# A change to a kernel

A Trainium2 kernel in Tile. Each change is traced through the code before it is run; then its result is given, and at the end why.

## The reference

~~~python
import jax, jax.numpy as jnp
from jax import lax
import numpy as np
D_MODEL = 1024
BATCH = 1
SEQ = 512
DEPTH = 1
CHUNK = 64
DN_HEADS = 8
DN_HEAD_DIM = 128
DN_WIDTH = DN_HEADS * DN_HEAD_DIM
DN_CONV = 4
CM_WIDTH = D_MODEL
CM_KERNEL = 31
N_BRANCH = 2
FFN_HIDDEN = -(-8 * D_MODEL // (3 * 256)) * 256
EPS = 1e-6
SPLITS = (DN_WIDTH, 2 * DN_WIDTH, 3 * DN_WIDTH, 4 * DN_WIDTH,
          4 * DN_WIDTH + DN_HEADS, 4 * DN_WIDTH + 2 * DN_HEADS,
          4 * DN_WIDTH + 2 * DN_HEADS + 2 * CM_WIDTH)
IN_COLS = 4 * DN_WIDTH + 2 * DN_HEADS + 2 * CM_WIDTH + N_BRANCH * D_MODEL
kernel_name = "hybrid_gdn_conformer_gated_block"
def rmsnorm(x, w):
    x32 = x.astype(jnp.float32)
    y = x32 * lax.rsqrt(jnp.mean(x32 * x32, axis=-1, keepdims=True) + EPS)
    return y.astype(x.dtype) * w
def layernorm(x, w, b):
    x32 = x.astype(jnp.float32)
    mu = jnp.mean(x32, axis=-1, keepdims=True)
    xc = x32 - mu
    y = xc * lax.rsqrt(jnp.mean(xc * xc, axis=-1, keepdims=True) + EPS)
    return y.astype(x.dtype) * w + b
def l2norm(x):
    return x * lax.rsqrt(jnp.sum(x * x, axis=-1, keepdims=True) + EPS)
def causal_depthwise_conv(x, w):
    K = w.shape[0]
    return lax.conv_general_dilated(
        x, w[:, None, :], window_strides=(1,), padding=[(K - 1, 0)],
        dimension_numbers=("NWC", "WIO", "NWC"), feature_group_count=x.shape[-1])
def gated_delta_rule_chunked(q, k, v, g, beta):
    q, k, v, g, beta = (t.astype(jnp.float32) for t in (q, k, v, g, beta))
    B, T, H, DK = q.shape
    DV = v.shape[-1]
    N = T // CHUNK
    chunk = lambda t: jnp.moveaxis(t.reshape(B, N, CHUNK, H, *t.shape[3:]), 3, 2)
    q = chunk(q) * (DK ** -0.5)
    k, v, g, beta = chunk(k), chunk(v), chunk(g), chunk(beta)
    gc = jnp.cumsum(g, axis=-1)
    idx = jnp.arange(CHUNK)
    tril = idx[:, None] >= idx[None, :]
    strict = idx[:, None] > idx[None, :]
    decay = jnp.exp(jnp.where(tril, gc[..., :, None] - gc[..., None, :], -jnp.inf))
    kk = jnp.einsum("bnhid,bnhjd->bnhij", k, k)
    m_low = jnp.where(strict, beta[..., :, None] * kk * decay, 0.0)
    t_mat = m_low + jnp.eye(CHUNK, dtype=jnp.float32)
    rhs = jnp.concatenate([v * beta[..., None], k * (beta * jnp.exp(gc))[..., None]], axis=-1)
    sol = lax.linalg.triangular_solve(t_mat, rhs, left_side=True, lower=True, unit_diagonal=True)
    u, w = sol[..., :DV], sol[..., DV:]
    attn = jnp.einsum("bnhid,bnhjd->bnhij", q, k) * decay
    q_dec = q * jnp.exp(gc)[..., None]
    g_last = gc[..., -1]
    k_dec = k * jnp.exp(g_last[..., None] - gc)[..., None]
    xs = tuple(jnp.moveaxis(t, 1, 0) for t in (u, w, attn, q_dec, k_dec, jnp.exp(g_last)))
    def step(S, xs_c):
        u_c, w_c, a_c, qd_c, kd_c, el_c = xs_c
        v_new = u_c - jnp.einsum("bhcd,bhde->bhce", w_c, S)
        o_c = jnp.einsum("bhcd,bhde->bhce", qd_c, S) + jnp.einsum("bhij,bhje->bhie", a_c, v_new)
        S = S * el_c[..., None, None] + jnp.einsum("bhcd,bhce->bhde", kd_c, v_new)
        return S, o_c
    S0 = jnp.zeros((B, H, DK, DV), jnp.float32)
    _, o = lax.scan(step, S0, xs)
    o = jnp.moveaxis(o, 0, 1)
    return jnp.moveaxis(o, 2, 3).reshape(B, T, H, DV)
def setup_inputs(seed: int = 0) -> dict:
    key = jax.random.key(seed)
    ks = jax.random.split(key, 24)
    L = DEPTH
    nrm = lambda k, shape, fan_in: jax.random.normal(k, shape, jnp.float32) * (fan_in ** -0.5)
    gain = lambda k, shape: 1.0 + 0.02 * jax.random.normal(k, shape, jnp.float32)
    small = lambda k, shape: 0.01 * jax.random.normal(k, shape, jnp.float32)
    dt = jnp.exp(jax.random.uniform(ks[7], (L, DN_HEADS), jnp.float32, np.log(1e-3), np.log(1e-1)))
    return {
        "x": jax.random.normal(ks[0], (BATCH, SEQ, D_MODEL), jnp.float32),
        "norm1_w": gain(ks[1], (L, D_MODEL)),
        "w_in": nrm(ks[2], (L, D_MODEL, IN_COLS), D_MODEL),
        "b_glu": small(ks[3], (L, 2 * CM_WIDTH)),
        "b_gates": small(ks[4], (L, N_BRANCH * D_MODEL)),
        "dn_conv_w": nrm(ks[5], (L, DN_CONV, 3 * DN_WIDTH), DN_CONV),
        "dn_A_log": jnp.log(jax.random.uniform(ks[6], (L, DN_HEADS), jnp.float32, 1.0, 16.0)),
        "dn_dt_bias": dt + jnp.log(-jnp.expm1(-dt)),
        "dn_norm_w": gain(ks[8], (L, DN_HEAD_DIM)),
        "dn_w_o": nrm(ks[9], (L, DN_WIDTH, D_MODEL), DN_WIDTH),
        "cm_dw_w": nrm(ks[10], (L, CM_KERNEL, CM_WIDTH), CM_KERNEL),
        "cm_dw_b": small(ks[11], (L, CM_WIDTH)),
        "cm_ln_w": gain(ks[12], (L, CM_WIDTH)),
        "cm_ln_b": small(ks[13], (L, CM_WIDTH)),
        "cm_w_pw2": nrm(ks[14], (L, CM_WIDTH, D_MODEL), CM_WIDTH),
        "cm_b_pw2": small(ks[15], (L, D_MODEL)),
        "w_out": nrm(ks[16], (L, D_MODEL, D_MODEL), D_MODEL),
        "norm2_w": gain(ks[17], (L, D_MODEL)),
        "ffn_w_gate_up": nrm(ks[18], (L, D_MODEL, 2 * FFN_HIDDEN), D_MODEL),
        "ffn_w_down": nrm(ks[19], (L, FFN_HIDDEN, D_MODEL), FFN_HIDDEN),
        "norm_f_w": gain(ks[20], (D_MODEL,)),
    }
def reference(x, norm1_w, w_in, b_glu, b_gates, dn_conv_w, dn_A_log, dn_dt_bias, dn_norm_w,
              dn_w_o, cm_dw_w, cm_dw_b, cm_ln_w, cm_ln_b, cm_w_pw2, cm_b_pw2, w_out,
              norm2_w, ffn_w_gate_up, ffn_w_down, norm_f_w):
    B, T, _ = x.shape
    for l in range(DEPTH):
        h = rmsnorm(x, norm1_w[l])
        proj = h @ w_in[l]
        q, k, v, z, b_raw, a_raw, glu, gates = jnp.split(proj, SPLITS, axis=-1)
        qkv = jax.nn.silu(causal_depthwise_conv(jnp.concatenate([q, k, v], axis=-1), dn_conv_w[l]))
        q, k, v = (t.reshape(B, T, DN_HEADS, DN_HEAD_DIM) for t in jnp.split(qkv, 3, axis=-1))
        q, k = l2norm(q.astype(jnp.float32)), l2norm(k.astype(jnp.float32))
        beta = jax.nn.sigmoid(b_raw.astype(jnp.float32))
        g = -jnp.exp(dn_A_log[l].astype(jnp.float32)) * jax.nn.softplus(
            a_raw.astype(jnp.float32) + dn_dt_bias[l].astype(jnp.float32))
        o = gated_delta_rule_chunked(q, k, v, g, beta).astype(x.dtype)
        o = rmsnorm(o, dn_norm_w[l]) * jax.nn.silu(z.reshape(B, T, DN_HEADS, DN_HEAD_DIM))
        out_a = o.reshape(B, T, DN_WIDTH) @ dn_w_o[l]
        ga, gb = jnp.split(glu + b_glu[l], 2, axis=-1)
        c = ga * jax.nn.sigmoid(gb)
        c = causal_depthwise_conv(c, cm_dw_w[l]) + cm_dw_b[l]
        c = jax.nn.silu(layernorm(c, cm_ln_w[l], cm_ln_b[l]))
        out_b = c @ cm_w_pw2[l] + cm_b_pw2[l]
        gate_a, gate_b = jnp.split(jax.nn.sigmoid(gates + b_gates[l]), 2, axis=-1)
        x = x + (gate_a * out_a + gate_b * out_b) @ w_out[l]
        h2 = rmsnorm(x, norm2_w[l])
        f_gate, f_up = jnp.split(h2 @ ffn_w_gate_up[l], 2, axis=-1)
        x = x + (jax.nn.silu(f_gate) * f_up) @ ffn_w_down[l]
    return rmsnorm(x, norm_f_w)
_drawn_inputs = setup_inputs
def setup_inputs(seed=0):
    import zlib
    import numpy as np
    out = dict(_drawn_inputs(seed))
    spreads = {}
    factors = {'norm1_w': 3.893,
     'b_glu': 62.169,
     'b_gates': 23.287,
     'dn_norm_w': 33.151,
     'cm_dw_b': 44.884,
     'cm_ln_w': 57.648,
     'cm_ln_b': 200.0,
     'cm_b_pw2': 185.964,
     'norm2_w': 12.751,
     'norm_f_w': 25.656}
    for name, (base, spread) in spreads.items():
        noise = np.random.default_rng([zlib.crc32(name.encode()), seed]).standard_normal(out[name].shape)
        drawn = base * np.exp(spread * noise) if base else spread * noise
        out[name] = __import__('jax').numpy.asarray(drawn.astype(out[name].dtype))
    for name, factor in factors.items():
        out[name] = (out[name] * factor).astype(out[name].dtype)
    return out
~~~

## The kernel

This version passes the check below. Parts that the changes do not touch are left out, as marked.

~~~python
from contextlib import ExitStack, contextmanager, nullcontext
import concourse.bass as bass
from concourse import mybir
from concourse._compat import with_exitstack
F32 = mybir.dt.float32
F32R = mybir.dt.float32r
I32 = mybir.dt.int32
AF = mybir.ActivationFunctionType
ALU = mybir.AluOpType
PSUM = bass.MemoryType.PSUM
DRAM = bass.MemoryType.DRAM
P = 128
T = 512
NT = 4
D = 1024
KD = 8
H = 8
FF = 22
OFF = 1600
PAD = 416
PAD3 = 368
START = 84
ROUND = 40
EPS = 1e-6
@with_exitstack
def block_kernel(ctx, tc, a):
    nc = tc.nc
    V, S, G, PE = nc.vector, nc.scalar, nc.gpsimd, nc.tensor
    small = ctx.enter_context(tc.tile_pool(name="small", bufs=1))
    wp = ctx.enter_context(tc.tile_pool(name="wp", bufs=3))
    pas = ctx.enter_context(ExitStack())
    pa_ = pas.enter_context(tc.tile_pool(name="pA", bufs=1))
    keep = ctx.enter_context(ExitStack())
    kp = keep.enter_context(tc.tile_pool(name="keep", bufs=1))
    base = ctx.enter_context(tc.tile_pool(name="base", bufs=1, side="right"))
    hps = ctx.enter_context(ExitStack())
    hp = hps.enter_context(tc.tile_pool(name="hp", bufs=1, side="right"))
    dram = ctx.enter_context(tc.tile_pool(name="scr", bufs=2, space=DRAM))
    base.tile([P, PAD3], F32, name="pad")
    cst = base.tile([P, 7 * P + 18], F32, name="cst")
# ... lines 41 to 43 left out
    vec = small.tile([P, 90], F32, name="vec")
# ... lines 45 to 47 left out
    rowp = small.tile([P, 2, H], F32, name="rowp")
    c4w = small.tile([P, 24, 4], F32, name="c4w")
    c31w = small.tile([P, KD, 31], F32, name="c31w")
    half = small.tile([P, 1], F32, name="half")
    V.memset(half, -0.5)
    half4 = small.tile([P, NT], F32, name="half4")
    V.memset(half4, -0.5)
    root4 = base.tile([P, NT], F32, name="root4")
    V.memset(root4, 0.5)
    one = small.tile([P, 1], F32, name="one")
    V.memset(one, 1.0)
    epsc = base.tile([P, 1], F32, name="epsc")
    V.memset(epsc, EPS)
    hh = hp.tile([P, KD, T], F32R, name="hh")
    hl = hp.tile([P, KD, T], F32R, name="hl")
    hhk, hlk = ([t[:, k, :] for k in range(KD)] for t in (hh, hl))
    mark = {}
    def marked(b, kind="drain"):
        mark[b.ins.engine, kind] = b.ins
        return b
    @contextmanager
    def behind(only=None):
        with ExitStack() as st:
            for i in list(mark.values()):
                if only is None or i.engine == only:
                    st.enter_context(tc.issue_after(i))
            yield
    loads = []
    def unit(ap, pool=None):
        aps = ap if isinstance(ap, tuple) else (ap,)
        n = T * len(aps) if isinstance(ap, tuple) else 1024
        raw, hi, lo = ((pool or wp).tile([P, n if pool else 1024], t, name=x)[:, 0:n]
                       for t, x in ((F32, "raw"), (F32R, "whi"), (F32R, "wlo")))
        for i, p in enumerate(aps):
            loads.append(nc.sync.dma_start(raw[:, i * T:(i + 1) * T] if len(aps) > 1 else raw, p))
        marked(S.activation(hi, raw, AF.Copy), "unit")
        marked(V.tensor_tensor(out=lo, in0=raw, in1=hi.bitcast(F32), op=ALU.subtract), "unit")
        return hi, lo
    def split3(ps, wt, xh, xl, first, last, mv=False):
        wh, wl = wt
        terms = ((wh, xh), (wh, xl), (wl, xh))
        for i, (w, m) in enumerate(terms):
            l, r = (m, w) if mv else (w, m)
            marked(PE.matmul(ps, l, r, start=first and i == 0, stop=last and i == 2))
    def col_tile(ps, ap, xh, xl):
        hi, lo = unit(ap)
        for k in range(KD):
            s = slice(k * P, (k + 1) * P)
            split3(ps, (hi[:, s], lo[:, s]), xh[k], xl[k], k == 0, k == KD - 1)
    psm = ctx.enter_context(tc.tile_pool(name="psm", bufs=3, space=PSUM))
    wbt, bat, swt, mrt = (kp.tile([P, T], F32, name="cv", bufs=KD) for _ in range(4))
    wbs = kp.tile([P, T], F32R, name="cv", bufs=KD)
    cv = [kp.tile([P, T], F32, name="cv", bufs=KD) for _ in range(KD)]
    tp = keep.enter_context(tc.tile_pool(name="tp", bufs=2))
    ph1 = ctx.enter_context(ExitStack())
    psg = ph1.enter_context(tc.tile_pool(name="psg", bufs=2, space=PSUM))
    psb = ph1.enter_context(tc.tile_pool(name="psb", bufs=1, space=PSUM))
    pst = ph1.enter_context(tc.tile_pool(name="pst", bufs=1, space=PSUM))
    psc = ph1.enter_context(tc.tile_pool(name="psc", bufs=1, space=PSUM))
    cs = []
    FK, F0 = FF // 2, 2
    sums = {n: dram.tile([FF - F0, P, T], F32, name=n, bufs=1) for n in ("s1", "s2", "s3", "s4")}
    gu = {n: a["wgu"][r * FF + F0:(r + 1) * FF][:, :, c * T:(c + 1) * T]
          for n, r, c in (("A11", 0, 0), ("A12", 0, 1), ("A21", 1, 0), ("A22", 1, 1))}
    def begin(n, m, i):
        with tc.issue_after(loads[-1].ins):
            nc.sync.dma_start(sums[n][2 * i:2 * i + 2], gu[m][2 * i:2 * i + 2])
    def plus(n, m, i, behind_):
        with tc.issue_after(behind_.ins):
            nc.gpsimd.dma_start(sums[n][5 * i:5 * i + 5], gu[m][5 * i:5 * i + 5] if m in gu else sums[m][5 * i:5 * i + 5],
                                accum_op=ALU.add, max_dma_last_dim=2048)
    mrow = dram.tile([H, NT, P], F32, name="mrow", bufs=1)
    with tc.tile_pool(name="st", bufs=2) as st:
        st.tile([P, PAD], F32, name="pad", bufs=1)
        uh = st.tile([P, KD, T], F32R, name="uh", bufs=1)
        ul = st.tile([P, KD, T], F32R, name="ul", bufs=1)
        xt = st.tile([P, KD, T], F32, name="xt", bufs=1)
        wb = wbt[:, 0:P].rearrange("p (k c) -> p k c", k=KD)
        early = [[p.tile([P, 1024], dt, name=n, **kw) for dt, n in ((F32, "raw"), (F32R, "whi"), (F32R, "wlo"))]
                 for p, kw in ((wp, {}), (wp, {}), (st, {}), (st, {}))]
        nc.sync.dma_start(vec, a["vec"])
        nc.scalar.dma_start(ident, a["cst"][:, 0:P])
        def load(u, q):
            s = slice(256 * q, 256 * q + 256)
            nc.sync.dma_start(early[u][0][:, s], a["win"][(40, 32, 41, 33)[u]][:, s])
        for q in range(4):
            nc.sync.dma_start(xt[:, 2 * q, :], a["xt"][2 * q])
            load(0, q)
            nc.sync.dma_start(xt[:, 2 * q + 1, :], a["xt"][2 * q + 1])
            if q == 0:
                nc.sync.dma_start(wb, a["wba"])
            for u in (1, 2):
                load(u, q)
        xtok = pa_.tile([P, NT, D], F32, name="A")
# ... lines 142 to 155 left out
        bps = psg.tile([P, T], F32, name="g")
        eps_ = [p.tile([P, T], F32, name=n) for p, n in ((psm, "mm"), (psm, "mm"), (psm, "mm"), (psb, "b"))]
# ... lines 158 to 172 left out
        ss = st.tile([P, 2, NT], F32, name="rms_ss", bufs=1)
# ... lines 174 to 176 left out
        G.tensor_tensor(out=ss[:, 1], in0=ss[:, 0], in1=half4, op=ALU.pow)
        ps = psg.tile([P, 4, P], F32, name="g")
        for n in range(NT):
            PE.matmul(ps[:, n, :], ss[:, 1, n:n + 1].broadcast_to([P, P]), ident, start=True, stop=True)
        rsb = st.tile([P, T], F32, name="rsb", bufs=1)
# ... lines 182 to 188 left out
        def glu0(i):
            sg = tp.tile([P, T], F32, name="sg")
            V.tensor_tensor(out=sg, in0=eps_[2 * i], in1=rsb, op=ALU.mult)
            S.activation(sg, sg, AF.Sigmoid, bias=b_glu[:, 8 + i:9 + i])
            c = tp.tile([P, T + 30], F32, name="c", bufs=3)
            V.memset(c[:, 0:30], 0.0)
            V.tensor_tensor(out=c[:, 30:], in0=eps_[2 * i + 1], in1=rsb, op=ALU.mult)
            V.scalar_tensor_tensor(out=c[:, 30:], in0=c[:, 30:], scalar=b_glu[:, i:i + 1], in1=sg,
                                   op0=ALU.add, op1=ALU.mult)
            cs.append(c)
# ... lines 199 to 208 left out
        bap = psg.tile([P, 4, P], F32, name="g")
# ... lines 210 to 215 left out
        sm = base.tile([P, 7, NT, H], F32, name="sm")
# ... lines 217 to 239 left out
    gp = ph1.enter_context(tc.tile_pool(name="gp", bufs=1))
    Y = gp.tile([P, NT, P], F32, name="Y")
    Q1 = gp.tile([P, NT, 64], F32, name="Q1")
    Q2 = gp.tile([P, NT, 64], F32, name="Q2")
    X = gp.tile([P, NT, 64], F32, name="X")
    Xd = gp.tile([P, NT, 64], F32, name="Xd")
    Yd = gp.tile([P, NT, 32], F32, name="Yd")
    Yl = gp.tile([P, NT, 64], F32, name="Yl")
    Ye = gp.tile([P, NT, P], F32, name="Ye")
    for t in (X, Y, Q1, Q2, Xd, Yd, Yl, Ye):
        G.memset(t, 0.0)
    def proj(j):
        ps = psm.tile([P, T], F32, name="mm")
        hi, lo = unit(a["win"][j])
        for k in range(KD):
            s = slice(k * P, (k + 1) * P)
            if k:
                yield
            split3(ps, (hi[:, s], lo[:, s]), hh[:, k, :], hl[:, k, :], k == 0, k == KD - 1)
        return ps
    def conv4(j, name):
        ps = yield from proj(j)
        acc = tp.tile([P, T], F32, name="acc4")
        S.activation(acc, ps, AF.Copy, scale=c4w[:, j, 3:4])
        for k in (2, 1, 0):
            s = 3 - k
            marked(V.scalar_tensor_tensor(out=acc[:, s:], in0=ps[:, :T - s], scalar=c4w[:, j, k:k + 1],
                                          in1=acc[:, s:], op0=ALU.mult, op1=ALU.add))
        o = gp.tile([P, NT, P], F32, name=name, bufs=1 if name == "vT" else 3)
        marked(S.activation(o.rearrange("p n t -> p (n t)"), acc, AF.Silu))
        yield
        return o
    zall = pa_.tile([P, H, T], F32, name="A")
    junk = tp.tile([P, T], F32, name="pa", bufs=1)
    def tok(src, pool, tag):
        ps = pool.tile([P, 4, P], F32, name=tag)
        for n in range(NT):
            PE.transpose(ps[:, n, :], src[:, n, :], ident)
        return ps
    def decay(h):
        DT = gp.tile([P, NT, P], F32, name="DT", bufs=2)
        nc.sync.dma_start(DT.rearrange("p n t -> p (n t)"),
                          mrow[h].rearrange("n t -> (n t)").partition_broadcast(P))
        G.tensor_tensor(out=DT, in0=DT, in1=neg.rearrange("p (a t) -> p a t", a=1).broadcast_to([P, NT, P]),
                        op=ALU.add)
        for n in range(NT):
            S.activation(DT[:, n, :], DT[:, n, :], AF.Exp, bias=nmc[:, n, h:h + 1])
        return DT
    def front(h, kT, DT):
        sq = junk[:, 0:P]
        ss = gp.tile([P, 8, NT], F32, name="ss", bufs=5)
# ... lines 291 to 293 left out
        kd = gp.tile([P, 3, P], F32, name="kd", bufs=3)
        for n in range(3):
            S.activation(kd[:, n, :], ps[:, n, :], AF.Copy, scale=kdf[:, n, h:h + 1])
        kk, rk, nk, nb2, b2 = ss[:, 3], ss[:, 4], ss[:, 5], ss[:, 6], ss[:, 7]
        V.tensor_scalar(out=kk, in0=ss[:, 0], scalar1=EPS, scalar2=None, op0=ALU.add)
        V.reciprocal(out=rk, in_=kk)
        G.tensor_tensor(out=nk, in0=kk, in1=root4, op=ALU.pow)
        V.tensor_tensor(out=nb2, in0=rk, in1=nbeta[:, :, h], op=ALU.mult)
        V.tensor_tensor(out=b2, in0=rk, in1=beta[:, :, h], op=ALU.mult)
        ps = psg.tile([P, 4, P], F32, name="g")
        for n in range(NT):
            PE.matmul(ps[:, n, :], kT[:, n, :], kT[:, n, :], start=True, stop=True)
        Un = gp.tile([P, NT, P], F32, name="Un", bufs=3)
        for n in range(NT):
            S.activation(Un[:, n, :], ps[:, n, :], AF.Copy, scale=nb2[:, n:n + 1])
        G.tensor_tensor(out=Un, in0=Un, in1=DT, op=ALU.mult)
        cp = gp.tile([P, NT, 32], F32, name="cp")
# ... lines 311 to 313 left out
        cc = gp.tile([P, NT, 16], F32, name="cc")
        S.activation(cc, cp[:, :, 0:16], AF.Copy, scale=mh1)
        V.scalar_tensor_tensor(out=cc, in0=cp[:, :, 16:32], scalar=mh2, in1=cc, op0=ALU.mult, op1=ALU.add)
        sc = dram.tile([8, 16, NT, 16], F32, name="sc")
        nc.sync.dma_start(sc.rearrange("b k n c -> (b k) n c"), cc)
        U = gp.tile([P, 16, NT, 16], F32, name="U", bufs=2)
# ... lines 320 to 322 left out
        Ud = gp.tile([P, NT, P], F32, name="Ud", bufs=3)
        G.tensor_tensor(out=Ud, in0=Un, in1=mc.rearrange("p (a t) -> p a t", a=1).broadcast_to([P, NT, P]),
                        op=ALU.mult)
        y = gp.tile([P, NT, 16], F32, name="y", bufs=3)
        S.copy(out=y, in_=idc.rearrange("p (a c) -> p a c", a=1).broadcast_to([P, NT, 16]))
        for k in range(15):
            w = 15 - k
            tm = gp.tile([P, NT, 16], F32, name="ytm")
# ... lines 331 to 334 left out
    def front2(kT, qT, vT, DT, ss):
        nk = ss[:, 5]
        ps = tok(vT, psg, "g")
        Vp = gp.tile([P, NT, P], F32, name="Vp", bufs=3)
        for n in range(NT):
            S.activation(Vp[:, n, :], ps[:, n, :], AF.Copy, scale=nk[:, n:n + 1])
        ps = psg.tile([P, 4, P], F32, name="g")
        for n in range(NT):
            PE.matmul(ps[:, n, :], kT[:, n, :], qT[:, n, :], start=True, stop=True)
        at = gp.tile([P, NT, P], F32, name="at", bufs=3)
        V.tensor_tensor(out=at, in0=ps, in1=DT, op=ALU.mult)
        qq = tp.tile([P, NT, P], F32, name="acc4")
        S.activation(qq, qT, AF.Square)
        ps = psg.tile([P, 4, P], F32, name="g")
# ... lines 349 to 352 left out
    def chain(h, kT, qT, ss, kd, b2, Un, Ud, Vp, at, yq, zs):
        sq = junk[:, 0:P]
        y = gp.tile([P, NT, 32], F32, name="yb")
        xc = gp.tile([P, NT, 32], F32, name="xc")
# ... lines 357 to 364 left out
        ps = psb.tile([P, 4, P], F32, name="b")
        for n in range(NT):
            PE.matmul(ps[:, n, 0:16], Ud[:, n, :], xc[:, n, 0:16], start=True, stop=True)
        Q0 = gp.tile([P, NT, 16], F32, name="Q0")
        S.activation(Q0, ps[:, :, 0:16], AF.Copy)
        yield 2
        ps = psb.tile([P, 4, P], F32, name="b")
# ... lines 372 to 385 left out
        ps = psb.tile([P, 4, P], F32, name="b")
# ... lines 387 to 394 left out
        ps = psb.tile([P, 4, P], F32, name="b")
# ... lines 396 to 405 left out
        ps = psb.tile([P, 4, P], F32, name="b")
# ... lines 407 to 410 left out
        ps = psb.tile([P, 4, P], F32, name="b")
# ... lines 412 to 415 left out
        o = gp.tile([P, NT, P], F32, name="o", bufs=3)
        Sp = None
        for n in range(NT):
            ps = pst.tile([P, 4, P], F32, name="st")
            if n == 0:
                R = Vp[:, 0, :]
            else:
                PE.matmul(ps[:, 0, :], kT[:, n, :], Sp, start=True, stop=True)
                PE.matmul(ps[:, 2, :], qT[:, n, :], Sp, start=True, stop=True)
                R = gp.tile([P, P], F32, name="R", bufs=3)
# ... lines 426 to 429 left out
            w = gp.tile([P, P], F32, name="w", bufs=2)
# ... lines 431 to 435 left out
            if n < NT - 1:
                Sn = gp.tile([P, P], F32, name="S", bufs=2)
# ... lines 438 to 444 left out
            else:
                Ae = gp.tile([P, P], F32, name="R", bufs=3)
# ... lines 447 to 455 left out
        tc.keep_in_program_order(G.tensor_tensor(out=ss[:, 4], in0=ss[:, 3], in1=half4, op=ALU.pow))
        ended.append([count[0], False, (h, o, ss, zs)])
    def scaled(h, o, ss, zs):
        with behind():
            for n in range(NT):
                S.activation(o[:, n, :], o[:, n, :], AF.Copy, scale=ss[:, 4, n:n + 1])
    def finish(h, o, ss, zs):
        with behind():
            ps = tok(o, psb, "b")
            V.scalar_tensor_tensor(out=zs, in0=ps.rearrange("p n t -> p (n t)"), scalar=dnw,
                                   in1=zs, op0=ALU.mult, op1=ALU.mult)
    def glu(i):
        pb = yield from proj(40 + i)
        sg = tp.tile([P, T], F32, name="sg")
        marked(S.activation(sg, pb, AF.Sigmoid, bias=b_glu[:, 8 + i:9 + i]))
        yield
        pa = yield from proj(32 + i)
        c = tp.tile([P, T + 30], F32, name="c", bufs=3)
        V.memset(c[:, 0:30], 0.0)
        marked(V.scalar_tensor_tensor(out=c[:, 30:], in0=pa, scalar=b_glu[:, i:i + 1], in1=sg,
                                      op0=ALU.add, op1=ALU.mult))
        cs.append(c)
        yield
    sacc = tp.tile([P, T], F32, name="sacc", bufs=1)
    def conv31(i, c):
        acc = psc.tile([P, T], F32, name="cps")
        S.activation(acc, c[:, 0:T], AF.Identity, scale=c31w[:, i, 0:1], bias=dw_b[:, i:i + 1])
        for k in range(1, 31):
            V.scalar_tensor_tensor(out=acc, in0=c[:, k:k + T], scalar=c31w[:, i, k:k + 1], in1=acc,
                                   op0=ALU.mult, op1=ALU.add)
        S.activation(cv[i], acc, AF.Copy)
        if i == 1:
            V.tensor_tensor(out=sacc, in0=cv[0], in1=cv[1], op=ALU.add)
        elif i > 1:
            V.tensor_tensor(out=sacc, in0=sacc, in1=cv[i], op=ALU.add)
    sgd = [dram.tile([P, T], F32, name="sgd", bufs=16) for _ in range(16)]
    def gate(i):
        ps = yield from proj(48 + i)
        sg = tp.tile([P, T], F32, name="sg")
        marked(S.activation(sg, ps, AF.Sigmoid, bias=b_gate[:, i:i + 1]))
        nc.sync.dma_start(sgd[i], sg)
        yield
    def ln_mean():
        ps = psm.tile([P, T], F32, name="mm")
        PE.matmul(ps, ones, sacc, start=True, stop=True)
        mu = tp.tile([P, T], F32, name="pa", bufs=1)
        S.activation(mu, ps, AF.Copy, scale=1.0 / D)
        vacc = tp.tile([P, T], F32, name="sacc", bufs=1)
        for i in range(KD):
# ... lines 505 to 507 left out
            else:
                sq2 = tp.tile([P, T], F32, name="acc4")
# ... lines 510 to 512 left out
    def ln_norm(vacc):
        ps = psm.tile([P, T], F32, name="mm")
        PE.matmul(ps, ones, vacc, start=True, stop=True)
        rstd = tp.tile([P, T], F32, name="pa", bufs=1)
        S.activation(rstd, ps, AF.Sqrt, scale=1.0 / D, bias=epsc)
        V.reciprocal(out=rstd, in_=rstd)
        for i in range(KD):
            V.tensor_tensor(out=cv[i], in0=cv[i], in1=rstd, op=ALU.mult)
            S.activation(cv[i], cv[i], AF.Silu, scale=ln_w[:, i:i + 1], bias=ln_b[:, i:i + 1])
    queue = []
    def step():
        while queue:
            try:
                next(queue[0])
            except StopIteration:
                queue.pop(0)
                continue
            count[0] += 1
            if count[0] % ROUND == 0:
                background()
            return True
        return False
    def close():
        if ended and count[0] - ended[0][0] > ROUND - 8:
            if ended[0][1]:
                finish(*ended.pop(0)[2])
            else:
                scaled(*ended[0][2])
                ended[0][1] = True
    def gates(a, b):
        for i in range(a, b):
            close()
            yield from gate(i)
    def background():
        prio = tc.cur_priority
        tc.cur_priority = prio + OFF
        while len(convs) < len(cs):
            conv31(len(convs), cs[len(convs)])
            convs.append(1)
        tc.cur_priority = prio
    def decays():
        yield 2
        gps = psg.tile([P, 4, P], F32, name="g")
        fl = lambda t: t.rearrange("p n h -> p (n h)")
        for i, m in enumerate((tri, suf, ones, mid)):
            PE.matmul(gps[:, i, 0:32], m, fl(g), start=True, stop=True)
        S.activation(fl(egc), gps[:, 0, 0:32], AF.Exp)
        S.activation(fl(kdf), gps[:, 1, 0:32], AF.Exp)
        S.activation(fl(egl), gps[:, 2, 0:32], AF.Exp)
        V.tensor_scalar(out=negc, in0=egc, scalar1=-1.0, scalar2=None, op0=ALU.mult)
        V.tensor_scalar(out=fl(nmc), in0=gps[:, 3, 0:32], scalar1=-1.0, scalar2=None, op0=ALU.mult)
        mps = psg.tile([P, 4, P], F32, name="g")
        PE.matmul(mps[0:32, 0, :], fl(g), mid, start=True, stop=True)
        mr = mrt[0:32, 0:P]
        S.activation(mr, mps[0:32, 0, :], AF.Copy)
        for n in range(NT):
            nc.sync.dma_start(mrow[:, n, :], mr[n * H:(n + 1) * H])
        dts.append(decay(0))
    def head(h, done):
# ... lines 572 to 576 left out
        for _ in range(2):
            next(v)
            yield
        DT = dts.pop(0)
# ... lines 581 to 588 left out
        def second():
            Vp, at = front2(k_, q_, v_, DT, ss)
            done.append((h, k_, q_, ss, kd, b2, Un, Ud, Vp, at, y, z_))
            yield 0
        chains.append([count[0] + 5, second()])
        yield
    def others():
        for i in range(2, KD):
            yield from glu(i)
        yield from gates(0, 16)
    def take(n):
        for _ in range(n):
            if next(rest, 0) == 0:
                return
            yield
    last = [None]
    done, ended, dts, convs, count, chains = [], [], [], [], [0], [[0, decays()]]
    rest = others()
    for h in range(H):
        queue.append(head(h, done))
        queue.append(take(8))
    queue.append(rest)
    nh = 0
    plan = [(60 + 80 * j + 8 * i, begin, n, m, i) for j, (n, m) in
            enumerate((("s1", "A21"), ("s3", "A11"), ("s2", "A11"), ("s4", "A12"))) for i in range(10)]
    plan += [(at + 20 * i, plus, n, m, i) for at, n, m in
             ((160, "s1", "A22"), (240, "s3", "A21"), (320, "s2", "s1"), (410, "s4", "s2")) for i in range(4)]
    plan.sort(key=lambda p: p[0])
    while step() or chains:
        while plan and plan[0][0] <= count[0]:
            _, f, *w = plan.pop(0)
            f(*w, *([last[0]] if f is plus else []))
        if nh < H and count[0] >= START + ROUND * nh:
            chains.append([0, chain(*done[nh])])
            nh += 1
        for c in list(chains):
            if c[0] <= count[0] or not queue:
                with behind():
                    n = next(c[1], None)
                if n is None:
                    chains.remove(c)
                else:
                    c[0] = count[0] + n
    background()
    for _, sc, e in ended:
        if not sc:
            scaled(*e)
        finish(*e)
    ph1.close()
    psw = ctx.enter_context(tc.tile_pool(name="psw", bufs=5, space=PSUM))
    ph2 = ctx.enter_context(ExitStack())
    mp = ph2.enter_context(tc.tile_pool(name="mp", bufs=2))
    mp.tile([P, PAD], F32, name="pad", bufs=1)
    def gate_of(i):
        sg = mp.tile([P, T], F32, name="gsl", bufs=2)
        nc.sync.dma_start(sg, sgd[i])
        return sg
    def split(src):
        hi = mp.tile([P, T], F32R, name="yh", bufs=KD)
        lo = mp.tile([P, T], F32R, name="yl", bufs=KD)
        S.activation(hi, src, AF.Copy)
        V.tensor_tensor(out=lo, in0=src, in1=hi.bitcast(F32), op=ALU.subtract)
        return hi, lo
    mas = []
    oh, ol = zip(*[split(zall[:, k, :]) for k in range(KD)])
    for j in range(KD):
# ... lines 655 to 658 left out
        ps = psm.tile([P, T], F32, name="mm")
        col_tile(ps, a["wo"][j], oh, ol)
        ma = mp.tile([P, T], F32, name="ma", bufs=KD + 1)
# ... lines 662 to 664 left out
    nw2 = mp.tile([P, D], F32, name="nw2", bufs=1)
    nc.gpsimd.dma_start(nw2, a["n2w"].partition_broadcast(P))
    mh, ml = [], []
    y1 = pa_.tile([P, NT, D], F32, name="A")
    for n in range(NT):
        nc.sync.dma_start(y1[:, n, :], a["x"][n])
    for j in range(KD):
        ps = psm.tile([P, T], F32, name="mm")
        col_tile(ps, a["wpw"][j], yh, yl)
        mb = tp.tile([P, T], F32, name="acc4")
        V.scalar_tensor_tensor(out=mb, in0=ps, scalar=b_pw2[:, j:j + 1], in1=gate_of(8 + j), op0=ALU.add, op1=ALU.mult)
        V.tensor_tensor(out=mb, in0=mb, in1=mas[j], op=ALU.add)
        mh.append(mp.tile([P, T], F32R, name="ma", bufs=KD + 1))
        ml.append(kp.tile([P, T], F32R, name="cv", bufs=KD))
        S.activation(mh[j], mb, AF.Copy)
        V.tensor_tensor(out=ml[j], in0=mb, in1=mh[j].bitcast(F32), op=ALU.subtract)
    ysp = [dram.tile([P, D], F32, name="ysp", bufs=NT) for _ in range(NT)]
    def tok_mm(wname, kts, xh, xl, post, between):
        for hf in range(2):
            acc = [psw.tile([P, T], F32, name="w") for _ in range(NT)]
            nu, tail = kts // 2, 3 if hf == 1 else 0
            def part(n, kp2, w):
                hi, lo = w
                ts = slice(n * P, (n + 1) * P)
                for kk in range(2):
                    k = 2 * kp2 + kk
                    s = slice(kk * 512, kk * 512 + 512)
                    split3(acc[n], (hi[:, s], lo[:, s]), xh[k][:, ts], xl[k][:, ts], k == 0, k == kts - 1, mv=True)
# ... lines 693 to 698 left out
            for n in range(NT):
# ... lines 700 to 704 left out
                post(hf, n, cs)
    def rms_half(ss, hf, n, cs, sq, last, y1=y1):
        S.activation(sq, y1[:, n, cs], AF.Square, scale=1.0 / 32, accum_out=ss[:, hf, n:n + 1])
        t = ss[:, 2, n:n + 1]
        G.tensor_scalar(out=t, in0=ss[:, hf, n:n + 1], scalar1=t if hf else EPS, scalar2=None, op0=ALU.add)
        if last:
            G.tensor_tensor(out=ss[:, 3, n:n + 1], in0=t, in1=half, op=ALU.pow)
    ss2 = mp.tile([P, 4, NT], F32, name="ss2", bufs=1)
    xs2 = mp.tile([P, NT, D], F32, name="xs2", bufs=1)
    def norm2(hf, n, cs):
        rms_half(ss2, hf, n, cs, tp.tile([P, T], F32, name="sg"), hf)
        if hf:
# ... lines 717 to 720 left out
            if n == NT - 1:
                transposes(2)
                for f in (0, FF):
                    first.append((psw.tile([P, T], F32, name="w"), unit(a["wgu"][f])))
# ... lines 725 to 727 left out
    def transposes(n):
        ts = slice(n * P, (n + 1) * P)
        for j in range(2):
            ps = psm.tile([P, 4, P], F32, name="mm")
            with behind(mybir.EngineType.PE):
                for c in range(4):
                    k = 4 * j + c
                    PE.transpose(ps[:, c, :], xs2[:, n, k * P:(k + 1) * P], ident)
            k4 = slice(4 * j, 4 * j + 4)
            S.activation(hh[:, k4, ts], ps, AF.Copy)
            V.tensor_tensor(out=hl[:, k4, ts], in0=ps, in1=hh[:, k4, ts].bitcast(F32), op=ALU.subtract)
    first = []
    def k_loop(ps, w, ts):
        for k in range(KD):
            s = slice(k * P, (k + 1) * P)
            split3(ps[:, ts], (w[0][:, s], w[1][:, s]), hh[:, k, ts], hl[:, k, ts], k == 0, k == KD - 1)
    tok_mm("wout", KD, mh, ml, norm2, transposes)
    ph2.close()
    keep.close()
    pas.close()
    TH, KH = T // 2, KD // 2
    t1, t2 = slice(0, TH), slice(TH, T)
    fp = ctx.enter_context(tc.tile_pool(name="fp", bufs=FF))
    fxs = ctx.enter_context(ExitStack())
    fx = fxs.enter_context(tc.tile_pool(name="fx", bufs=1))
    fqs = ctx.enter_context(ExitStack())
    fq = fqs.enter_context(tc.tile_pool(name="fq", bufs=1, side="right"))
    fms, set1 = [], []
    def xsplit(hi, lo, src):
        S.activation(hi, src, AF.Copy)
        V.tensor_tensor(out=lo, in0=src, in1=hi.bitcast(F32), op=ALU.subtract)
    def tt(out, in0, in1, op, eng=V):
        return eng.tensor_tensor(out=out, in0=in0, in1=in1, op=op)
    def xset():
        return tuple(ff.tile([P, T], F32R, name=n, bufs=FK) for n in ("fh", "fl"))
    def hidden():
        fms.append(fp.tile([P, T], F32, name="fm"))
        return fms[-1]
    def operands(f):
        if f < FK:
            set1.append(xset())
            hi, lo = (t[:, t1] for t in set1[f])
            xsplit(hi, lo, fms[f][:, t1])
            return
        b, fm = fms[f - FK], fms[f]
        s1 = fq.tile([P, TH], F32, name="s1")
        tt(s1, b[:, t2], fm[:, t2], ALU.subtract)
        hi, lo = (t[:, t2] for t in set1[f - FK])
        xsplit(hi, lo, s1)
        tt(b[:, t2], b[:, t1], b[:, t2], ALU.subtract, G)
        last[0] = tt(b[:, t1], s1, b[:, t1], ALU.subtract, G)
    for f in range(F0):
        if f:
            pg, pu = (psm.tile([P, T], F32, name="mm") for _ in range(2))
            col_tile(pg, a["wgu"][f], hhk, hlk)
        else:
            pg, pu = first[0][0], first[1][0]
            k_loop(*first[0], slice(2 * P, T))
        sg = fq.tile([P, T], F32, name="cw", bufs=2)
        S.activation(sg, pg, AF.Silu)
        if f:
            col_tile(pu, a["wgu"][FF + f], hhk, hlk)
        else:
            k_loop(*first[1], slice(2 * P, T))
        tt(hidden(), pu, sg, ALU.mult)
    kl, kh = slice(0, KH), slice(KH, KD)
    xb = []
    for i, (ks, ts, eng) in enumerate(((kl, t1, V), (kl, t2, V), (kh, t2, V), (kh, t1, G))):
        xb.append(fx.tile([P, KH, TH], F32, name="xb%d" % i))
        tt(xb[i], hh[:, ks, ts].bitcast(F32), hl[:, ks, ts].bitcast(F32), ALU.add, eng)
    b11, b12, b22, b21 = xb
    tt(b11, b11, b12, ALU.subtract)
    tt(b12, b22, b12, ALU.subtract, G)
    tt(b22, b22, b11, ALU.add)
    tt(b21, b22, b21, ALU.subtract)
    T2, T3, T4 = ([fq.tile([P, KH, TH], F32R, name="%s%d" % (n, i)) for n in ("th", "tl")] for i in range(3))
    xsplit(*T4, b21)
    S.activation(T2[0], b22, AF.Copy, scale=-1.0)
    V.scalar_tensor_tensor(out=T2[1], in0=b22, scalar=-1.0, in1=T2[0].bitcast(F32), op0=ALU.mult, op1=ALU.subtract)
    xsplit(*T3, b12)
    B11, B21, B22 = ([t[:, ks, ts] for t in (hh, hl)] for ks, ts in ((kl, t1), (kh, t1), (kh, t2)))
    T1 = [t[:, kl, t2] for t in (hh, hl)]
    def hprod(ps, w, i, x):
        for k in range(KH):
            c = slice(i * T + k * P, i * T + k * P + P)
            split3(ps, (w[0][:, c], w[1][:, c]), x[0][:, k, :], x[1][:, k, :], k == 0, k == KH - 1)
    bank = lambda: psw.tile([P, T], F32, name="w")
    bank2 = lambda: psm.tile([P, T], F32, name="mm")
    def pair(f):
        z = [bank() for _ in range(4)] if f % 2 == 0 else [bank(), bank2(), bank2(), bank2()]
        s = lambda n: sums[n][f - F0]
        w = unit(a["wgu"][f])
        w46 = unit((a["wgu"][FF + f][:, T:], s("s2")))
        hprod(z[0][:, t1], w, 0, B11)
        hprod(z[1][:, t1], w, 1, B21)
        hprod(z[2][:, t1], w46, 0, T4)
        w37 = unit((s("s4"), s("s3")))
        hprod(z[0][:, t2], w46, 1, T2)
        cw = fq.tile([P, T], F32, name="cw", bufs=2)
        S.copy(out=cw[:, t1], in_=z[0][:, t1])
        u = fq.tile([P, TH], F32, name="cu")
        tt(u, cw[:, t1], z[0][:, t2], ALU.add)
        hprod(z[1][:, t2], w37, 0, B22)
        w5 = unit((s("s1"),))
        hprod(z[3][:, t1], w37, 1, T3)
        v = fq.tile([P, TH], F32, name="cv2")
        tt(v, u, z[3][:, t1], ALU.add)
        if f == F0:
            xsplit(*T1, b11)
        hprod(z[2][:, t2], w5, 0, T1)
        tt(cw[:, t2], u, z[2][:, t2], ALU.add)
        fm = hidden()
        tt(fm.rearrange("p (i t) -> p i t", i=2), z[2].rearrange("p (i t) -> p i t", i=2),
           v.rearrange("p (a t) -> p a t", a=1).broadcast_to([P, 2, TH]), ALU.add)
        tt(cw, cw, z[1], ALU.add)
        S.activation(cw, cw, AF.Silu)
        V.scalar_tensor_tensor(out=fm, in0=fm, scalar=-1.0, in1=cw, op0=ALU.mult, op1=ALU.mult)
    wsum = [dram.tile([P, 4, T], F32, name="wsum", bufs=FK) for _ in range(FK)]
    def dsums(k):
        r = fs.tile([P, 4, T], F32, name="wst")
        nc.gpsimd.dma_start(r, a["wdn"][k].rearrange("p (i c) -> p i c", i=4))
        b11, b12, b21, b22 = (r[:, i, :] for i in range(4))
        tt(b22, b12, b22, ALU.add, G)
        tt(b12, b11, b12, ALU.add, G)
        tt(b11, b22, b11, ALU.add, G)
        tt(b21, b11, b21, ALU.add, G)
        nc.gpsimd.dma_start(wsum[k], r)
    ff, nk = None, 0
    for f in range(F0, FF):
        pair(f)
        if ff is None:
            fxs.close()
            ff = ctx.enter_context(tc.tile_pool(name="ff", bufs=FK))
            fss = ctx.enter_context(ExitStack())
            fs = fss.enter_context(tc.tile_pool(name="fs", bufs=1))
            for i in range(F0):
                operands(i)
        operands(f)
        while nk < FK and f >= F0 + 5 * nk // 3:
            dsums(nk)
            nk += 1
    fss.close()
    fqs.close()
    hps.close()
    dp = ctx.enter_context(tc.tile_pool(name="dp", bufs=2, side="right"))
    nfw = dp.tile([P, D], F32, name="nfw", bufs=1)
    nc.gpsimd.dma_start(nfw, a["nfw"].partition_broadcast(P))
    y2 = dp.tile([P, NT, D], F32, name="y2", bufs=1)
    ss3 = dp.tile([P, 5, NT], F32, name="ss3", bufs=1)
    o0 = [dp.tile([P, T], F32, name="o0", bufs=2) for _ in range(2)]
    c1, c2 = slice(0, T), slice(T, D)
    def squares(hf, n, cs, last=False):
        rms_half(ss3, hf, n, cs, dp.tile([P, T], F32, name="rms_sq", bufs=1)[:, 0:cs.stop - cs.start], last, y2)
    def scaled_out(n, cs, eng):
        o = dp.tile([P, T], F32, name="o1")
        V.scalar_tensor_tensor(out=o, in0=y2[:, n, cs], scalar=ss3[:, 3, n:n + 1], in1=nfw[:, cs],
                               op0=ALU.mult, op1=ALU.mult)
        eng.dma_start(a["out"][n][:, cs], o)
    def first_half(n):
        squares(0, n, c1)
        G.tensor_tensor(out=o0[n], in0=y2[:, n, c1], in1=nfw[:, c1], op=ALU.mult)
    def out(n):
        S.activation(o0[n], o0[n], AF.Copy, scale=ss3[:, 3, n:n + 1])
        nc.scalar.dma_start(a["out"][n][:, c1], o0[n])
        scaled_out(n, c2, nc.sync)
    def add(n, cs, what, op=ALU.add, eng=V):
        tt(y2[:, n, cs], y2[:, n, cs], what, op, eng)
    def prods(w, i, x, j, accs, first, last):
        ws, xs = slice(i * T, i * T + T), [slice(j * TH + n * P, j * TH + n * P + P) for n in range(2)]
        for acc, ts in zip(accs, xs):
            split3(acc, (w[0][:, ws], w[1][:, ws]), x[0][:, ts], x[1][:, ts], first, last, mv=True)
# ... lines 899 to 911 left out
    def set_2(k):
        set2.append(xset())
        xsplit(*set2[k], fms[k])
    def set_3(k):
        set3.append(xset())
        xsplit(*set3[k], fms[FK + k])
        tt(fms[k][:, t1], fms[FK + k][:, t1], fms[k][:, t1], ALU.add, G)
    def set_4(k):
        if k % 2 == 0:
            set4.append(xset())
        hi, lo = (t[:, k % 2 * TH:k % 2 * TH + TH] for t in set4[k // 2])
        xsplit(hi, lo, fms[k][:, t1])
# ... lines 924 to 928 left out
    u = [dp.tile([P, T], F32, name="u") for _ in range(2)]
# ... lines 930 to 933 left out
        add(n, c1, u[n], eng=G)
    p6, p7 = [bank(), bank2()], [bank2(), bank2()]
    two(lambda k: (wt(k, 2), wt(k, 3)), set2, p6 + p7, set_3)
    for n in range(2):
        tt(u[n], u[n], p6[n], ALU.add)
        add(n, c2, u[n], ALU.subtract, G)
        v = dp.tile([P, T], F32, name="v")
# ... lines 941 to 947 left out
    for k2 in range((FK + 1) // 2):
        ws.append(unit(tuple(wd(k, 3) for k in range(2 * k2, min(2 * k2 + 2, FK)))))
    def part(k, n, ps, c, cw, first, last):
        w, x, j = ws[k // 2], set4[k // 2], k % 2
        cs, ts = slice(j * T + c, j * T + c + cw), slice(j * TH + n * P, j * TH + n * P + P)
        split3(ps, (w[0][:, cs], w[1][:, cs]), x[0][:, ts], x[1][:, ts], first, last, mv=True)
# ... lines 954 to 1016 left out
def kernel(**inputs):
# ... lines 1018 to 1024 left out
    for name, v in _layout(inputs).items():
        arrays[f"in_{name}_dram"] = v
        aps[name] = nc.dram_tensor(f"in_{name}_dram", v.shape, _mybir.dt.from_np(v.dtype), kind="ExternalInput").ap()
    aps["out"] = nc.dram_tensor("out_0_dram", (NT, P, D), _mybir.dt.float32, kind="ExternalOutput").ap()
# ... lines 1029 to 1033 left out
~~~

## The check

Each version is built for the chip and then run in the instruction-level simulator with its race detector on. The run must end, and the outputs must be finite and agree with the reference within bounds. A version can fail by a data race, a semaphore race, a deadlock, NaN or inf, wrong values, a read of memory that it has not written, or a refusal by the build. The simulator fills memory that was never written with NaN and refuses most reads of bytes that still belong to an earlier tile. Tile gives a tile its slot at its first write; tiles of one tag take their slots in the order in which the code first writes them, while other ready work may be reordered; a deadlock over slots is found when the kernel is built.

## Change 1, to the kernel above

~~~diff
--- before.py
+++ after.py
@@ -72,7 +72,8 @@
                 if only is None or i.engine == only:
                     st.enter_context(tc.issue_after(i))
             yield
-    loads = []
+    loads, start_feed = [], [False]
+    last = [None]
     def unit(ap, pool=None):
         aps = ap if isinstance(ap, tuple) else (ap,)
         n = T * len(aps) if isinstance(ap, tuple) else 1024
@@ -80,6 +81,8 @@
                        for t, x in ((F32, "raw"), (F32R, "whi"), (F32R, "wlo")))
         for i, p in enumerate(aps):
             loads.append(nc.sync.dma_start(raw[:, i * T:(i + 1) * T] if len(aps) > 1 else raw, p))
+        if start_feed[0] and feed:
+            feed_one(last[0])
         marked(S.activation(hi, raw, AF.Copy), "unit")
         marked(V.tensor_tensor(out=lo, in0=raw, in1=hi.bitcast(F32), op=ALU.subtract), "unit")
         return hi, lo
@@ -105,17 +108,20 @@
     pst = ph1.enter_context(tc.tile_pool(name="pst", bufs=1, space=PSUM))
     psc = ph1.enter_context(tc.tile_pool(name="psc", bufs=1, space=PSUM))
     cs = []
-    FK, F0 = FF // 2, 2
+    FK, F0 = FF // 2, 6
     sums = {n: dram.tile([FF - F0, P, T], F32, name=n, bufs=1) for n in ("s1", "s2", "s3", "s4")}
     gu = {n: a["wgu"][r * FF + F0:(r + 1) * FF][:, :, c * T:(c + 1) * T]
           for n, r, c in (("A11", 0, 0), ("A12", 0, 1), ("A21", 1, 0), ("A22", 1, 1))}
-    def begin(n, m, i):
+    feed = [("s1", 0)] + [w for p in range(FF - F0) for w in (("s3", p), ("s2", p), ("s1", p + 1), ("s4", p))]
+    feed = [(*w, *{"s1": ("A21", gu["A22"]), "s3": ("A11", gu["A21"]), "s2": ("A11", sums["s1"]),
+                   "s4": ("A12", sums["s2"])}[w[0]]) for w in feed if w[1] < FF - F0]
+    fed = []
+    def feed_one(behind_):
+        n, p, m, other = feed.pop(0)
         with tc.issue_after(loads[-1].ins):
-            nc.sync.dma_start(sums[n][2 * i:2 * i + 2], gu[m][2 * i:2 * i + 2])
-    def plus(n, m, i, behind_):
-        with tc.issue_after(behind_.ins):
-            nc.gpsimd.dma_start(sums[n][5 * i:5 * i + 5], gu[m][5 * i:5 * i + 5] if m in gu else sums[m][5 * i:5 * i + 5],
-                                accum_op=ALU.add, max_dma_last_dim=2048)
+            nc.sync.dma_start(sums[n][p], gu[m][p])
+        with tc.issue_after((fed[-1] if fed else behind_).ins):
+            fed.append(nc.gpsimd.dma_start(sums[n][p], other[p], accum_op=ALU.add, max_dma_last_dim=2048))
     mrow = dram.tile([H, NT, P], F32, name="mrow", bufs=1)
     with tc.tile_pool(name="st", bufs=2) as st:
         st.tile([P, PAD], F32, name="pad", bufs=1)
@@ -601,7 +607,6 @@
             if next(rest, 0) == 0:
                 return
             yield
-    last = [None]
     done, ended, dts, convs, count, chains = [], [], [], [], [0], [[0, decays()]]
     rest = others()
     for h in range(H):
@@ -609,15 +614,8 @@
         queue.append(take(8))
     queue.append(rest)
     nh = 0
-    plan = [(60 + 80 * j + 8 * i, begin, n, m, i) for j, (n, m) in
-            enumerate((("s1", "A21"), ("s3", "A11"), ("s2", "A11"), ("s4", "A12"))) for i in range(10)]
-    plan += [(at + 20 * i, plus, n, m, i) for at, n, m in
-             ((160, "s1", "A22"), (240, "s3", "A21"), (320, "s2", "s1"), (410, "s4", "s2")) for i in range(4)]
-    plan.sort(key=lambda p: p[0])
     while step() or chains:
-        while plan and plan[0][0] <= count[0]:
-            _, f, *w = plan.pop(0)
-            f(*w, *([last[0]] if f is plus else []))
+        start_feed[0] = count[0] >= 340
         if nh < H and count[0] >= START + ROUND * nh:
             chains.append([0, chain(*done[nh])])
             nh += 1
@@ -797,7 +795,7 @@
         tt(xb[i], hh[:, ks, ts].bitcast(F32), hl[:, ks, ts].bitcast(F32), ALU.add, eng)
     b11, b12, b22, b21 = xb
     tt(b11, b11, b12, ALU.subtract)
-    tt(b12, b22, b12, ALU.subtract, G)
+    last[0] = tt(b12, b22, b12, ALU.subtract, G)
     tt(b22, b22, b11, ALU.add)
     tt(b21, b22, b21, ALU.subtract)
     T2, T3, T4 = ([fq.tile([P, KH, TH], F32R, name="%s%d" % (n, i)) for n in ("th", "tl")] for i in range(3))
@@ -845,7 +843,8 @@
     wsum = [dram.tile([P, 4, T], F32, name="wsum", bufs=FK) for _ in range(FK)]
     def dsums(k):
         r = fs.tile([P, 4, T], F32, name="wst")
-        nc.gpsimd.dma_start(r, a["wdn"][k].rearrange("p (i c) -> p i c", i=4))
+        with tc.issue_after(last[0].ins):
+            nc.gpsimd.dma_start(r, a["wdn"][k].rearrange("p (i c) -> p i c", i=4))
         b11, b12, b21, b22 = (r[:, i, :] for i in range(4))
         tt(b22, b12, b22, ALU.add, G)
         tt(b12, b11, b12, ALU.add, G)
~~~

### Trace

1. The diff, hunk by hunk.
 - `loads, start_feed = [], [False]` and `last = [None]` move to the top of the kernel.
 - `unit` gains a call `feed_one(last[0])` after its loads.
 - `F0` goes from 2 to 6. The DRAM tiles `sums` shrink to [16, P, T], and each `gu` slice starts 6 in.
 - `begin`, `plus` and `plan` go. The list `feed`, the list `fed` and `feed_one` replace them, one [P, T] block at a time.
 - `last = [None]` before the queue is removed.
 - `start_feed[0] = count[0] >= 340` enters the step loop.
 - `last[0]` takes the GpSimd subtract that makes `b12`.
 - `dsums` puts its load behind `last[0]`.

2. The new names. `unit` tests `start_feed[0]` first, so `feed` is not looked up before it is bound. `last` is one cell of `block_kernel`; `split3`, `rms_half` and `prods` have a parameter of that name but use it only locally. Can `last[0]` still be None at the first feed? The printed lines set it only late, so an earlier setter is in an omitted line. The old `plus` read `.ins` of it from count 160, so that setter had run by then. The new first use is at count 340 or later, and the cell is not reset any more between.

3. The feed list. The entries are s1[0], then s3[p], s2[p], s1[p+1], s4[p]. After the filter w[1] < 16 there are 1 + 16·4 − 1 = 64, four for each of 16 blocks. First trip: s1[0] = A21[0] + A22[0]. Next, s3[0] = A11 + A21, then s2[0] = A11 + s1[0], whose source was completed two entries before. Then s1[1], and s4[0] = A12 + s2[0]. Middle, p = 8: s1[8] lies in group 7, ahead of s2[8]. Last, p = 15: s3, s2, s4, with s1[16] filtered out. The formulas match those of the removed `plan`.

4. Is each accumulating DMA ordered with its plain write? The Trainium skill's DMA page says that two DMAs are not ordered by their queue and that an accumulate reads its destination and writes it later, so a completion wait is needed. Both accesses name `sums[n][p]`, a tile of pool `dram`, so Tile tracks write after write and read after write and emits waits. `issue_after` adds issue order only, and nothing here depends on it for data. The accumulate is on GpSimd, the legal engine for it, with float32 on both sides.

5. Does each block exist before `pair` traces its read? `count` advances eight per projection, and the 16 gates alone come to 128 steps. The queue has roughly 8·40 steps for heads and takes, then about 160 more, so around 17 units follow count 340. After them come 8 for `wo`, 8 for `wpw`, several in `tok_mm` (partly left out), 2 in `first`, and 2 each for f = 1..5, which is 10. That is over 45 feeds. Block p needs the first 4p+5 entries, and each pair adds four more feeds while `feed` has entries. Pair 6 needs 5; pair 21 needs 64, with 60 more `unit` calls already made by the earlier 15 pairs, more than the entries left in `feed`. The count closes this.

6. Can the new edges make a cycle? Each edge goes from a later traced DMA to an earlier instruction: `loads[-1]`, `fed[-1]` or `last[0]`. Data edges also point backwards. The feeds go DRAM to DRAM and take no slot of `wp`. No cycle appears.

7. `F0 = 6` in the direct loop. f = 0 uses the two banks of `first`; f = 1..5 take two `mm` tiles each of three, and `cw` rotates over two. `fm` has FF = 22 slots, and 6 + 16 = 22 hidden tiles are made. f % 2 in `pair` starts at an even f as before, and `f == F0` builds T1 on the first pair.

8. `F0 = 6` in the operands. After pair(6), `operands(0..5)` append set1[0..5], then operands(6) appends set1[6]. The index `set1[f]` agrees each time, up to f = 10. For f = 11..21, `set1[f - FK]` is 0..10. The pool `ff` has FK = 11 slots for 11 sets. This agrees.

9. `F0 = 6` in the `dsums` loop: `while nk < FK and f >= F0 + 5 * nk // 3`. The thresholds are F0 + 0, 1, 3, 5, 6, 8, 10, 11, 13, 15, 16 for nk = 0..10. With F0 = 2 the last is 18, below the last f of 21. With F0 = 6:
 - f = 6: threshold 6 for nk = 0, so dsums(0); nk = 1 needs 7.
 - f = 14: nk = 5 needs 6 + 8 = 14, so dsums(5).
 - f = 21: nk = 9 needs 6 + 45 // 3 = 21, so dsums(9); nk becomes 10, and that needs 6 + 50 // 3 = 22.
 The range ends at 21, so dsums(10) is not called.

10. Does anything else write `wsum[10]`? The only writer printed is `nc.gpsimd.dma_start(wsum[k], r)` in `dsums`. The lines after the loop are printed without a gap: `fss.close()`, `fqs.close()`, `hps.close()`. The pool `fs`, which `dsums` allocates from, is closed there, so a later call is not plausible.

11. Is `wsum[10]` read? The definitions of `wt` and `wd` are left out. The final loops cover all FK blocks: `for k2 in range((FK + 1) // 2)` with `wd(k, 3)` for k up to min(2·5 + 2, 11) − 1 = 10. `wsum` is made with FK = 11 tiles to hold the combined down weights, and the Strassen-like product needs them for each k. So block 10's combined weights come from a DRAM tile with no write.

12. The new issue order in `dsums`: for f = 6..10 `last[0]` is the `b12` subtract, for f ≥ 11 the last subtract of `operands(f)`. Both are on GpSimd and earlier in the trace. No fault.

13. Weighing. The feed scheme holds. The constant F0 also shifts the thresholds of an unchanged loop, and the last of 11 down-weight blocks is left unwritten on every schedule. The forecast is that the load of `wsum[10]` is caught as a read of memory that was not written. Were it let through, NaN would follow; a refusal by the build for a tile without a writer is a smaller possibility.

Verdict before the run: it reads memory that it has not written, or goes out of bounds (chance of passing: 3 in 100).

### Result

The version produced NaN or inf.

~~~text
NonfiniteError: wsum_6693 has 65536 nan elements, 100%
~~~

## Trying a fix

Step 9 found this: `dsums(10)` is never called. `wsum_6693` is a `wsum` tile, likely block 10, and the 65536 NaN elements equal one [P, T] quarter, 128 × 512. The repair must bring the threshold for `nk` = 10 to at most f = 21; `F0 = 6` stays.

~~~diff
--- before.py
+++ after.py
@@ -863,5 +863,5 @@
                 operands(i)
         operands(f)
-        while nk < FK and f >= F0 + 5 * nk // 3:
+        while nk < FK and f >= F0 + 3 * nk // 2:
             dsums(nk)
             nk += 1
~~~

The thresholds become 6, 7, 9, 10, 12, 13, 15, 16, 18, 19 and 21, so all 11 blocks are written before `fss.close()`. No tile is added, and `fs` keeps its one `wst` slot, whose reuse Tile orders. The reads of `sums` come before the failing one in the trace and drew no message. The remaining risk is a fault in the omitted last part, such as wrong values, that the NaN hid. Chance of passing: 88 in 100.

The patched version passed the check.

The run confirms the new thresholds (the patched version was not run on a chip). The patch cures the fault: `dsums(10)` now runs at f = 21, and every part of the change is kept. The cause's "must bring the threshold" is too strong, since a call after the loop and before `fss.close()` would also write the block. The try's "likely block 10" can be firmer: the message names a `wsum` tile, `dsums` wrote blocks 0 to 9 in full before the patch, and block 10 is the only one that it left out. The left-out `wt` and `wd` hide only where and by which quarter it is read.

## Why change 1 failed

The rule that the simulator fills unwritten memory with NaN is in the check's text; the missing write is in the code, where `dsums` holds the only printed write of `wsum[k]`. With `F0` = 2 the last threshold was 18, which protected these lines before the change. A chip would be harmed as well: the down projection would use leftover DRAM bytes as weights (not run).

The trace in hindsight. The trace found the fault, but its forecast put another kind of failure first. Step 9 decided it and holds. Step 13 is false in "the load of `wsum[10]` is caught as a read of memory that was not written": the run reports a non-finite value, the kind of failure that the step kept as second. Step 11 rested on the left-out `wt` and `wd`; the message settles that a `wsum` quarter is read. Steps 2 and 5 rested on left-out lines, for the early setter of `last[0]` and for the counts of `head` and `tok_mm`. The failing run bears out step 2: the version was built and simulated, and a None in `last[0]` at the first feed would have stopped the build at `.ins`. Neither run settles the exact counts of step 5, though the patched version passed with the feed scheme untouched. No second fault showed.

To carry over. When a constant that starts a loop is raised while its end stays fixed, recompute every threshold built on that constant for the last index and count the calls against the tiles they must write. In this simulator a float32 DRAM tile left unwritten is reported as NaN when a load reads it.
